# A change to a kernel

A Trainium2 kernel in raw Bass. Each change is traced through the code before it is run; then its result is given, and at the end why.

## The inputs

From the reference program:

~~~python
D_MODEL = 2048
BATCH = 1
SEQ = 256
DEPTH = 1
HEAD_DIM = 128
LRU_BLOCKS = 6
LRU_BD = 128
LRU_W = LRU_BLOCKS * LRU_BD
LRU_C = 8.0
CONV_W = 4
SWA_HEADS = 6
SWA_W = SWA_HEADS * HEAD_DIM
DILATED_PATTERNS = ((128, 1), (512, 4), (2048, 16))
SB_HEADS = 4
SB_W = SB_HEADS * HEAD_DIM
MIX_W = LRU_W + SWA_W + SB_W
IN_W = 2 * LRU_W + 3 * SWA_W + 3 * SB_W
Q_BLOCK = 128
REL_BUCKETS = 32
REL_MAX_DIST = 2048
PEER_HEADS = 8
PEER_NKEYS = 128
PEER_EXPERTS = PEER_NKEYS * PEER_NKEYS
PEER_DQ = 256
PEER_TOPK = 16
TOK_BLOCK = 128
NEG_INF = -1e30
EPS = 1e-6
kernel_name = "hybrid_lru_dilated_stickbreak_peer_block"
_drawn_inputs = setup_inputs
def setup_inputs(seed: int = 0) -> dict:
    key = jax.random.key(seed)
    ks = jax.random.split(key, 24)
    D = D_MODEL
    f32 = jnp.float32
    def nrm(k, shape, s):
        return jax.random.normal(k, shape, f32) * s
    u = jax.random.uniform(ks[13], (DEPTH, LRU_W), f32, minval=0.9, maxval=0.999)
    sig = u ** (1.0 / LRU_C)
    lam = jnp.log(sig) - jnp.log1p(-sig)
    return {
        "x": nrm(ks[0], (BATCH, SEQ, D), 1.0),
        "c": nrm(ks[1], (BATCH, D), 1.0),
        "w_mod": nrm(ks[2], (DEPTH, D, 6 * D), 0.5 * D ** -0.5),
        "b_mod": nrm(ks[3], (DEPTH, 6 * D), 0.02),
        "norm_mix": 1.0 + nrm(ks[4], (DEPTH, D), 0.02),
        "norm_ffn": 1.0 + nrm(ks[5], (DEPTH, D), 0.02),
        "w_in": nrm(ks[6], (DEPTH, D, IN_W), D ** -0.5),
        "conv_w": nrm(ks[7], (DEPTH, CONV_W, LRU_W), CONV_W ** -0.5),
        "conv_b": nrm(ks[8], (DEPTH, LRU_W), 0.02),
        "lru_w_rec": nrm(ks[9], (DEPTH, LRU_BLOCKS, LRU_BD, LRU_BD), LRU_BD ** -0.5),
        "lru_b_rec": nrm(ks[10], (DEPTH, LRU_W), 0.02),
        "lru_w_in": nrm(ks[11], (DEPTH, LRU_BLOCKS, LRU_BD, LRU_BD), LRU_BD ** -0.5),
        "lru_b_in": nrm(ks[12], (DEPTH, LRU_W), 0.02),
        "lru_lambda": lam,
        "rel_bias": nrm(ks[14], (REL_BUCKETS, SWA_HEADS), 0.1),
        "gnorm_lru": 1.0 + nrm(ks[15], (DEPTH, LRU_W), 0.02),
        "gnorm_swa": 1.0 + nrm(ks[16], (DEPTH, SWA_W), 0.02),
        "gnorm_sb": 1.0 + nrm(ks[17], (DEPTH, SB_W), 0.02),
        "w_out": nrm(ks[18], (DEPTH, MIX_W, D), MIX_W ** -0.5),
        "peer_wq": nrm(ks[19], (DEPTH, D, PEER_HEADS * PEER_DQ), D ** -0.5),
        "peer_subkeys": nrm(ks[20], (DEPTH, PEER_HEADS, 2, PEER_NKEYS, PEER_DQ // 2), (PEER_DQ // 2) ** -0.5),
        "peer_u": nrm(ks[21], (DEPTH, PEER_EXPERTS, D), D ** -0.5),
        "peer_v": nrm(ks[22], (DEPTH, PEER_EXPERTS, D), 1.0),
        "final_norm": 1.0 + nrm(ks[23], (D,), 0.02),
    }
def setup_inputs(seed=0):
    import zlib
    import numpy as np
    out = dict(_drawn_inputs(seed))
    spreads = {}
    factors = {'norm_mix': 3.73,
     'conv_b': 2.819,
     'lru_b_rec': 31.574,
     'lru_b_in': 24.613,
     'rel_bias': 3.337,
     'gnorm_lru': 96.27,
     'gnorm_swa': 99.625,
     'gnorm_sb': 124.255,
     'final_norm': 23.201,
     'norm_ffn': 18.718}
    for name, (base, spread) in spreads.items():
        noise = np.random.default_rng([zlib.crc32(name.encode()), seed]).standard_normal(out[name].shape)
        drawn = base * np.exp(spread * noise) if base else spread * noise
        out[name] = jnp.asarray(drawn.astype(out[name].dtype))
    for name, factor in factors.items():
        out[name] = (out[name] * factor).astype(out[name].dtype)
    return out
~~~

## The kernel

This version passes the check below. Parts that the changes do not touch are left out, as marked.

~~~python
from contextlib import ExitStack
import concourse.bass as bass
import numpy as np
from concourse import mybir
P = 128
F32 = mybir.dt.float32
F32R = mybir.dt.float32r
I32 = mybir.dt.int32
U32 = mybir.dt.uint32
ALU = mybir.AluOpType
ACT = mybir.ActivationFunctionType
AX = mybir.AxisListType
T = 256
TT = T // P
D = 2048
KD = D // P
EPS = 1e-6
LRU_N, SWA_H, SB_H = 6, 6, 4
CONV_W = 4
LRU_C = 8.0
HEAD_SCALE = 128.0 ** -0.5
PATTERNS = ((128, 1), (512, 4), (2048, 16))
BUCKETS, MAX_DIST = 32, 2048
NEG_INF = -1e30
TAKEN = -3.0e38
PEER_H, TOPK = 8, 16
HC = 2 * PEER_H
NB = 128
XA, QC, KC, VC, QB, KB, VB, GA, NZ = 0, 6, 10, 14, 18, 24, 30, 36, 42
N_OUT = NZ
N_WQ = N_OUT + KD
N_U = N_WQ + KD
W_RING = 4
N_SLAB = KD
# ... lines 35 to 38 left out
M_ALL = M_G2 + KD
M_RING0 = 6
M_RING = 4
M_MID = 24
GB = 2
FIRST = 12
EARLY = 20
LAG = 24
NV = NB // GB
assert LAG % (4 * GB) == 0
TAILS = LAG // GB // 4
V_TAIL = NV - 4 * TAILS + 2
GT = 4
TQ = 4
TW = T // TQ
SPREADS = T // GT
HOT_RING = 4
PAR = {}
# ... lines 57 to 62 left out
N_PAR = _at
CST = {"ident": (0, P), "iota": (P, P)}
N_CST = 2 * P
MIX = {"after": (0, P), "strict": (P, T), "bar": (P + T, T), "times": (P + 2 * T, T)}
N_MIX = P + 3 * T
N_SHIFT = T + P
class Steps:
    def __init__(self, engine, sem):
        self.engine, self.sem, self.n = engine, sem, 0
    def did(self, ins):
        ins.then_inc(self.sem, 1)
        self.n += 1
        return self.n
    def settle(self, n=None):
        self.engine.wait_ge(self.sem, self.n if n is None else n)
def hybrid_block(nc, xT, par, cst, mixc, shifts, relb, wmod, wst, lruw, subk, vtab, rel_dram, gates_dram, res_dram, out):
    ctx = ExitStack()
    with ctx:
        def sem(name):
            return ctx.enter_context(nc.semaphore(name))
        base = (nc.sbuf_base + 31) // 32 * 32
        size = (nc.sbuf_usable_end - base) // 4 - 8
        ctx.enter_context(nc.sbuf_tensor("slab", [P, size], F32))
        def at(name, kb, shape, dt=F32):
            assert kb * 256 + int(np.prod(shape)) <= size, name
            return nc.alloc_sbuf_tensor_at(name, [P, *shape], dt, offset=base + int(kb * 1024))
        par_sb = at("par_sb", 0, [N_PAR])
        cst_sb = at("cst_sb", 1, [N_CST])
        ones = at("ones", 2, [P])
        small = at("small", 2.5, [256])
        modv = at("modv", 3.5, [6, KD])
        coef = at("coef", 4, [2, KD])
        ms = at("ms", 4.25, [3, T])
        rstd = at("rstd", 7.25, [3, T])
# ... lines 97 to 157 left out
        yacc = at("yacc", 173.5, [D])
        gring = at("gring", 181.5, [2, TQ, GB, TW])
        praw = at("praw", 185.5, [2, GB, T])
        plo = at("plo", 185.5, [2, GB, T], F32R)
        phi = at("phi", 189.5, [2, GB, T], F32R)
        act_u = at("act_u", 193.5, [LAG, T])
        y0 = at("y0", 141.5, [D])
        res2 = at("res2", 109.5, [KD, T])
        squares3 = at("squares3", 61.5, [KD, T])
        ps = ctx.enter_context(nc.psum_tensor("ps", [P, 8, 512], F32))
        def banks(b, *shape):
            n = int(np.prod(shape))
            flat = ps[:, b:b + (n + 511) // 512, :].rearrange("p a b -> p (a b)")[:, 0:n]
            names = "abcd"[:len(shape)]
            if len(shape) == 1:
                return flat
            return flat.rearrange(f"p ({' '.join(names)}) -> p {' '.join(names)}",
                                  **{names[i]: shape[i] for i in range(1, len(shape))})
# ... lines 176 to 184 left out
        ps_so = banks(2, SWA_H, T)
        ps_ssq = [banks(5, 2, T)[:, 0], banks(5, 2, T)[:, 1], banks(6, T)]
        ps_sc = [banks(2 + i, TT, P) for i in range(4)]
        ps_spread = [banks(4 + i, GT, P) for i in range(HOT_RING)]
        ps_y0 = [banks(2 + i, 512) for i in range(4)]
        ps_y1 = [banks(6, 512), banks(7, 512)]
        def pcol(name, i=0, n=None):
            a, w = PAR[name]
            return par_sb[:, a + i:a + i + (w - i if n is None else n)]
        def mixcol(name, i=0):
            a, w = MIX[name]
            return mix_sb[:, a + i:a + w]
        ident, iota = cst_sb[:, 0:P], cst_sb[:, P:2 * P]
# ... lines 198 to 204 left out
        def mod_tile(m):
            if m < M_G1:
                slot = m % M_RING0
                return (mod_first[:, slot] if slot < 4 else mod_ring[slot - 4][:]), s_m0[slot], (m // M_RING0 + 1) * 16
            if m < M_G2:
                slot, turn = m % M_RING, (m - M_G1) // M_RING
            else:
                slot, turn = 2 + m % 2, (M_G2 - M_G1) // M_RING + (m - M_G2) // 2
            return mod_ring[slot][:], s_m[slot], (turn + 1) * 16
        def tile_of(tensor, i):
            return tensor[:, bass.ds(i, 1)].rearrange("p o t -> p (o t)")
# ... lines 216 to 226 left out
        s_sq, s_ssq, s_ms, s_root = sem("squared"), sem("square_sums"), sem("mean_squares"), sem("roots")
# ... lines 228 to 233 left out
        s_wmm, s_wev = sem("chunk_products"), sem("chunks_evacuated")
# ... lines 235 to 244 left out
        s_sqk = sem("x1_tiles_squared")
# ... lines 246 to 248 left out
        s_hot, s_gmm, s_gev = sem("one_hots"), sem("gates_spread"), sem("gates_staged")
        s_gst = [sem(f"gates_stored{q}") for q in range(TQ)]
        s_hhi, s_h1, s_h2 = sem("h_hi_tiles"), sem("h1_tiles"), sem("h2_tiles")
        s_whi, s_wlo, s_vhi, s_vlo = sem("w_hi_ready"), sem("w_lo_ready"), sem("v_hi_ready"), sem("v_lo_ready")
        s_pm, s_phi, s_plo = sem("weights_ready"), sem("weights_hi_ready"), sem("weights_lo_ready")
        s_y0mm, s_vmm, s_yadd = sem("y0_group_products"), sem("y1_products"), sem("y1_added")
        s_y0e, s_yt, s_x2, s_o, s_st = (sem("y0_evacuated"), sem("y_transposed"), sem("x2_tiles"), sem("out_tiles"),
                                        sem("out_stored"))
        block = ctx.enter_context(nc.Block())
        def stretch(engine, n0, n1, body, per=4):
            if n1 - n0 >= 2 * per:
                assert (n1 - n0) % per == 0
                with engine.Fori(0, (n1 - n0) // per) as i:
                    for j in range(per):
                        body((n0 + j) % per, i * per + (n0 + j), i, n0 + j)
            else:
                for n in range(n0, n1):
                    body(n % per, n, 0, n)
        def turns(i, n, ring, per=4):
            return i * (per // ring) + (n // ring + 1)
        @block.sync
        def _(sp):
# ... lines 271 to 276 left out
            def load_mod(m):
                tile, loaded, _ = mod_tile(m)
                sp.dma_start(tile, wmod[m]).then_inc(loaded, 16)
            def load_w(slot, n):
                sp.dma_start(wraw[:, slot], wst[bass.ds(n, 1)].rearrange("o p k c -> (o p) k c")).then_inc(s_w[slot], 16)
# ... lines 282 to 303 left out
            for m in range(M_G1 + M_MID + 2, M_G2):
                sp.wait_ge(s_modacc, m - M_RING + 1)
                load_mod(m)
            sp.wait_ge(s_wev, N_WQ)
            sp.dma_start(res_dram, res[:]).then_inc(s_spill, 16)
            for m in range(M_G2, M_ALL):
                sp.wait_ge(s_modacc, m - 1)
                load_mod(m)
            def load_v(j, n):
                sp.dma_start(vraw[:, j], vtab[bass.ds(n, 1)].rearrange("o p d -> (o p) d")).then_inc(s_v[j], 16)
            def load_g(half, n):
                sp.dma_start(gring[:, half].rearrange("p q b t -> p q (b t)"),
                             gates_dram[:, :, bass.ds(n * GB, GB), :].rearrange("q a b t -> a q (b t)")).then_inc(s_g[half], 16)
            lead = LAG + W_RING
            for g in range(2):
# ... lines 319 to 325 left out
                for j in range(GB):
                    load_v(g * GB + j, g * GB + j)
            def next_group(half, n):
                sp.wait_ge(s_pm, n - 1)
                load_g(half, n)
                sp.wait_ge(s_vmm, n * 4 - 4)
                for j in range(GB):
                    load_v(half * GB + j, n * GB + j)
# ... lines 334 to 340 left out
            def load_tail(slot, n):
                sp.dma_start(wraw[:, slot].rearrange("p k c -> p (k c)"),
                             vtab[bass.ds(n, 1)].rearrange("o p d -> (o p) d")).then_inc(s_w[slot], 16)
# ... lines 344 to 349 left out
            with sp.Fori(0, TAILS - 1) as i:
                for g in range(2):
                    n = V_TAIL - 2 + g
                    sp.wait_ge(s_pm, i * 4 + (n + 1))
                    load_g(g, i * 4 + (n + 2))
                    sp.wait_ge(s_vmm, i * 16 + (n + 1) * 4)
                    for j in range(GB):
                        load_v(g * GB + j, i * (4 * GB) + ((n + 4) * GB + j))
                for g in range(2):
                    n = V_TAIL + g
                    sp.wait_ge(s_pm, i * 4 + (n + 1))
                    load_g(g, i * 4 + (n + 2))
                    sp.wait_ge(s_vmm, i * 16 + (n + 1) * 4)
                    for j in range(GB):
                        load_tail((N_U + NB + g * GB + j) % W_RING, i * (4 * GB) + ((n + 4) * GB + j))
            for g in range(2):
                sp.wait_ge(s_pm, NV - 3 + g)
                load_g(g, NV - 2 + g)
        @block.tensor
        def _(pe):
            mm = nc.tensor.matmul
            flip = nc.tensor.transpose
            def three(dst, hi, lo, src_hi, src_lo, first, last):
                mm(dst, hi, src_hi, start=first, stop=False)
                mm(dst, hi, src_lo, start=False, stop=False)
                return mm(dst, lo, src_hi, start=False, stop=last)
            def chunk(j, n, i, k, src=hid, between=None, tiles=None, free=None):
                pe.wait_ge(s_wev, n - 1 if free is None else free)
                pe.wait_ge(s_w[j], turns(i, k, W_RING) * 16)
                for kk in range(KD):
                    if tiles:
                        pe.wait_ge(tiles[0], kk + 1)
                    r = mm(ps_w[k % 2], wraw[:, j, kk, :], src[:, kk, :], start=(kk == 0), stop=(kk == KD - 1))
                    if kk == KD - 1:
                        r.then_inc(s_wmm, 1)
                    if between:
                        between(kk)
            def sum_squares(dst, sq, tiles):
                for i, kk in enumerate(tiles):
                    r = mm(dst, ones[:], sq[:, kk, :], start=(i == 0), stop=(i == len(tiles) - 1))
                r.then_inc(s_ssq, 1)
            pe.wait_ge(s_ones, 1)
            pe.wait_ge(s_diag, 1)
# ... lines 393 to 395 left out
            for kk in range(KD):
                if kk % 4 == 0:
                    pe.wait_ge(s_sq, kk // 4 + 1)
                r = mm(banks(7, T), ones[:], squares0[:, kk, :], start=(kk == 0), stop=(kk == KD - 1))
            r.then_inc(s_ssq, 1)
            pe.wait_ge(s_relw, 1)
            pe.wait_ge(s_csrow, 1)
# ... lines 403 to 405 left out
            pe.wait_ge(s_relrow, 1)
            pe.wait_ge(s_ms, 1)
            for kk in range(N_SLAB):
                pe.wait_ge(s_w[kk % W_RING], (kk // W_RING + 1) * 16)
# ... lines 410 to 418 left out
            def turn_values(first, rounds):
                for g, (z0, h0) in enumerate(rounds):
                    for i in range(4):
                        tt, h = first[g][i]
                        r = flip(ps_vt[g][:, i, :], z[:, z0 + h, tt * P:(tt + 1) * P], ident)
                    r.then_inc(s_vt, 1)
# ... lines 425 to 494 left out
            def x1_square(tile, n, first=False, last=False):
                pe.wait_ge(s_sqk, n)
                r = mm(ps_ssq[2], ones[:], sq_ring[:, tile % 4, :], start=first, stop=last, skip_group_check=True)
                return r
            def out_chunk(j, n, i, k):
                chunk(j, n, i, k, tiles=(s_y,) if k == N_OUT else None)
                if k > N_OUT:
                    r = x1_square((k - N_OUT - 1) % 4, n - N_OUT, first=(k == N_OUT + 1 and isinstance(n, int)))
                    r.then_inc(s_ssq, 1)
# ... lines 504 to 510 left out
            def scores(hc):
                pe.wait_ge(s_wev, N_WQ + hc + 1)
                if hc >= 4:
                    pe.wait_ge(s_scr, hc - 3)
                for tt in range(TT):
                    r = mm(ps_sc[hc % 4][:, tt, :], qry[:, hc % 4, tt * P:(tt + 1) * P], subk_sb[:, hc, :],
                           start=True, stop=True)
                r.then_inc(s_sc, 1)
# ... lines 519 to 522 left out
            def h2_chunk(j, n, i, k):
                chunk(j, n, i, k, src=h32)
# ... lines 525 to 534 left out
            pe.wait_ge(s_pkr, 2)
            def spread(r_, n, first=False):
                pe.wait_ge(s_hot, n + 1)
                if not first:
                    pe.wait_ge(s_gev, n - (HOT_RING - 1))
                for t in range(GT):
                    r = mm(ps_spread[r_][:, t, :], hot_a[:, r_, t, :], hot_b[:, r_, t, :], start=True, stop=True)
                r.then_inc(s_gmm, 1)
            per = SPREADS // (EARLY - FIRST)
            def chunk_and_spreads(j, n, i, k):
                def between(kk):
                    if (kk + 1) % (KD // per) == 0:
                        m = (k - N_U - FIRST) * per + kk // (KD // per)
                        spread(m % HOT_RING, i * (4 * per) + m, first=(m < HOT_RING and isinstance(n, int)))
                chunk(j, n, i, k, src=h32, between=between)
# ... lines 550 to 552 left out
            def u_block(j, n, i, k):
                if k == N_U + EARLY:
                    pe.wait_ge(s_h, KD)
                pe.wait_ge(s_wlo, n - (N_U + EARLY - 1))
                pe.wait_ge(s_wev, n - 1)
                for kk in range(KD):
                    r = three(ps_w[k % 2], whi[:, j, kk, :], wlo[:, j, kk, :], h_hi[:, kk, :], h_lo[:, kk, :],
                              kk == 0, kk == KD - 1)
                r.then_inc(s_wmm, 1)
            for n in range(N_U + EARLY, N_U + LAG):
                u_block(n % 4, n, 0, n)
            v_ring = [(vhi[b], vlo[:, b]) for b in range(2 * GB)]
            w_ring = [tuple(w[:, (N_U + NB + b) % W_RING].rearrange("p k c -> p (k c)") for w in (whi, wlo))
                      for b in range(W_RING)]
            def v_group(half_, n, split, blocks, first=False, last=False):
                pe.wait_ge(s_plo, n + 1)
                for j in range(GB):
                    pe.wait_ge(split[0], split[1] + (j + 1))
                    wh, wl = phi[:, half_, j, 0:P], plo[:, half_, j, 0:P]
                    for u in range(4):
                        vh, vl = (v[:, u * 512:(u + 1) * 512] for v in blocks[j])
                        mm(ps_y0[u], wh, vh, start=(first and j == 0), stop=False, skip_group_check=True)
                        mm(ps_y0[u], wh, vl, start=False, stop=False, skip_group_check=True)
                        r = mm(ps_y0[u], wl, vh, start=False, stop=(last and j == GB - 1), skip_group_check=True)
                if last:
                    r.then_inc(s_y0mm, 1)
                for u in range(4):
                    if not (first and u < 2):
                        pe.wait_ge(s_yadd, n * 4 + (u - 1))
                    for j in range(GB):
                        wh, wl = phi[:, half_, j, P:T], plo[:, half_, j, P:T]
                        vh, vl = (v[:, u * 512:(u + 1) * 512] for v in blocks[j])
                        mm(ps_y1[u % 2], wh, vh, start=(j == 0), stop=False)
                        mm(ps_y1[u % 2], wh, vl, start=False, stop=False)
                        r = mm(ps_y1[u % 2], wl, vh, start=False, stop=(j == GB - 1))
                    r.then_inc(s_vmm, 1)
            def from_v(g, n, m, **kw):
                v_group(g, n, (s_vlo, m * GB), v_ring[g * GB:g * GB + GB], **kw)
            def from_w(g, n, m, **kw):
                v_group(g, n, (s_wlo, m - (N_U + EARLY)), w_ring[g * GB:g * GB + GB], **kw)
            loops = (NB - LAG) // (2 * GB)
            for g in range(2):
# ... lines 595 to 598 left out
            with pe.Fori(1, loops) as i:
                for g in range(2):
                    for j in range(GB):
                        n = N_U + LAG + g * GB + j
                        u_block(n % 4, i * (2 * GB) + n, i, n)
                    from_v(g, i * 2 + g, i * 2 + g)
            def turn(i, last=False):
                for g in range(2):
                    from_v(g, i * 4 + (V_TAIL - 2 + g), i * 2 + (V_TAIL - 2 + g))
                for g in range(2):
                    from_w(g, i * 4 + (V_TAIL + g), i * (2 * GB) + (N_U + NB + g * GB), last=(last and g == 1))
            with pe.Fori(0, TAILS - 1) as i:
                turn(i)
            turn(TAILS - 1, last=True)
            pe.wait_ge(s_y0e, 4)
            pe.wait_ge(s_yadd, NV * 4)
            for kk in range(KD):
                if kk >= 4:
                    pe.wait_ge(s_x2, kk - 3)
                flip(banks(kk % 4, TT, P)[:, 0, :], y0[:, kk * P:(kk + 1) * P], ident)
                flip(banks(kk % 4, TT, P)[:, 1, :], yacc[:, kk * P:(kk + 1) * P], ident).then_inc(s_yt, 1)
            for kk in range(KD):
                pe.wait_ge(s_sqk, KD + kk + 1)
                r = mm(banks(7, T), ones[:], squares3[:, kk, :], start=(kk == 0), stop=(kk == KD - 1))
                r.then_inc(s_ssq, 1)
        @block.scalar
        def _(act):
            A = nc.scalar.activation
            own = Steps(act, s_act)
            act.wait_ge(s_par, 16)
            A(csil, pcol("c"), ACT.Exp, scale=-1.0).then_inc(s_silu_e, 1)
            own.did(A(tiny[0], pcol("lam"), ACT.Abs))
            own.settle()
            A(tiny[1], tiny[0], ACT.Exp, scale=-1.0).then_inc(s_lam, 1)
            for q in range(4):
                act.wait_ge(s_x[q], 16)
                A(squares0[:, 4 * q:4 * q + 4], x0[:, 4 * q:4 * q + 4], ACT.Square).then_inc(s_sq, 1)
            act.wait_ge(s_csps, 1)
            A(csil_row[:], ps_csil.rearrange("p k c -> p (k c)"), ACT.Copy).then_inc(s_csrow, 1)
            def root(n, m):
                act.wait_ge(s_ms, n)
                A(ms[:, 0:m, :], ms[:, 0:m, :], ACT.Sqrt).then_inc(s_root, 1)
            root(1, 1)
            act.wait_ge(s_relps, 1)
            A(rel_rows[:], ps[:, 0:SWA_H, 0:N_SHIFT], ACT.Copy).then_inc(s_relrow, 1)
            def load_w(slot, n):
                act.dma_start(wraw[:, slot], wst[bass.ds(n, 1)].rearrange("o p k c -> (o p) k c")).then_inc(s_w[slot], 16)
            def multiplied(j, n, i, k):
                act.wait_ge(s_wmm, n + 1)
                load_w(j, n + 4)
            for kk in range(KD):
# ... lines 650 to 653 left out
                A(hid[:, kk, :], hid[:, kk, :], ACT.Identity, bias=modv[:, 0, kk:kk + 1],
                  scale=coef[:, 0, kk:kk + 1]).then_inc(s_h1, 1)
            for n in (N_SLAB - 3, N_SLAB - 2):
                multiplied(n % 4, n, 0, n)
            for n in range(N_SLAB):
                if n < N_SLAB - 2:
                    act.wait_ge(s_acc, n // 2 + 1)
                elif n == N_SLAB - 2:
                    multiplied((N_SLAB - 1) % 4, N_SLAB - 1, 0, N_SLAB - 1)
                A(z[:, n], ps_acc[n], ACT.Copy).then_inc(s_wev, 1)
            def evac(j, n, i, k):
                multiplied(j, n, i, k)
                A(tile_of(z, n if k < GA else n - GA), ps_w[k % 2], ACT.Copy).then_inc(s_wev, 1)
            stretch(act, 16, 18, evac)
            def values(first, m):
                for g in range(m):
                    act.wait_ge(s_vt, first + g + 1)
                    if first == 0:
                        A(vs[:, g, SWA_H:], ps_vt[g], ACT.Copy).then_inc(s_vev, 1)
                    elif g == 0:
                        A(vs[:, 0, 0:4], ps_vt[0], ACT.Copy).then_inc(s_vev, 1)
                    elif g == 1:
                        own.did(A(vs[:, 0, 4:6], ps_vt[1][:, 0:2], ACT.Copy))
                        A(vs[:, 1, 0:2], ps_vt[1][:, 2:4], ACT.Copy).then_inc(s_vev, 1)
                    else:
                        A(vs[:, 1, 2:6], ps_vt[2], ACT.Copy).then_inc(s_vev, 1)
# ... lines 680 to 737 left out
            def square_tile(j, n, i, k):
                multiplied(j, n, i, k)
                act.wait_ge(s_wev, n + 1)
                if not (isinstance(n, int) and n < N_OUT + 4):
                    act.wait_ge(s_ssq, n - (N_OUT + 4) + 1 + 4)
                A(sq_ring[:, (k - N_OUT) % 4, :], tile_of(res, n - N_OUT), ACT.Square).then_inc(s_sqk, 1)
# ... lines 744 to 753 left out
            def score_out(hc):
                act.wait_ge(s_sc, hc + 1)
                A(score[:, :, hc, :], ps_sc[hc % 4], ACT.Copy).then_inc(s_scr, 1)
# ... lines 757 to 763 left out
            def gelu(n, k, b):
                act.wait_ge(s_wmm, n + 1)
                A(tile_of(act_u, b % LAG), ps_w[k % 2], ACT.Gelu_apprx_tanh).then_inc(s_wev, 1)
            def early_gelu(b):
                n = N_U + b
                multiplied(n % 4, n, 0, n)
                gelu(n, n, b)
# ... lines 771 to 782 left out
            def w_hi(j, n, i, k):
                act.wait_ge(s_w[j], turns(i, k, W_RING) * 16)
                A(whi[:, j], wraw[:, j], ACT.Copy).then_inc(s_whi, 1)
# ... lines 786 to 802 left out
            def v_hi(b, i, m):
                act.wait_ge(s_v[b], i * 16 + (m + 1) * 16)
                A(vhi[b], vraw[:, b], ACT.Copy).then_inc(s_vhi, 1)
            def p_hi(half_, n):
                act.wait_ge(s_pm, n + 1)
                A(phi[:, half_], praw[:, half_], ACT.Copy).then_inc(s_phi, 1)
# ... lines 809 to 817 left out
            p_hi(0, 0)
            def ahead(g, i, u_next=True):
                n = i * 2 + g
                if u_next:
                    for j in range(GB):
                        k = N_U + LAG + GB + g * GB + j
                        w_hi(k % 4, 0, i, k)
                k = LAG + g * GB
                gelu(i * (2 * GB) + (N_U + k), k, i * (2 * GB) + k)
                for j in range(GB):
                    k = (g + 1) * GB + j
                    v_hi(k % 4, i, k // 4)
                p_hi(1 - g, n + 1)
                k = LAG + g * GB + 1
                gelu(i * (2 * GB) + (N_U + k), k, i * (2 * GB) + k)
# ... lines 833 to 838 left out
            def v_next(g, i, n, m):
                for j in range(GB):
                    v_hi(g * GB + j, i, m)
                p_hi(g, n)
            def w_next(g, i):
                for j in range(GB):
                    k = N_U + NB + g * GB + j
                    w_hi(k % 4, 0, i, k)
                p_hi(g, i * 4 + (V_TAIL + g))
# ... lines 848 to 853 left out
            v_next(1, 0, NV - 3, turn + TAILS - 1)
            w_next(0, TAILS - 1)
            w_next(1, TAILS - 1)
            act.wait_ge(s_y0mm, 1)
            for u in range(4):
                A(y0[:, u * 512:(u + 1) * 512], ps_y0[u], ACT.Copy).then_inc(s_y0e, 1)
            act.wait_ge(s_vmm, NV * 4)
            for kk in range(KD):
                act.wait_ge(s_x2, kk + 1)
                A(squares3[:, kk, :], res2[:, kk, :], ACT.Square).then_inc(s_sqk, 1)
            root(4, 1)
        @block.vector
        def _(dve):
            V = nc.vector
            own = Steps(dve, s_dve)
            def mean_root(srcs, sums, n, each=None):
                dve.wait_ge(s_ssq, sums)
                for i, (src, width) in enumerate(srcs):
                    r = V.tensor_scalar(ms[:, i, :], src, 1.0 / width, EPS, ALU.mult, ALU.add)
                    if i < len(srcs) - 1:
                        own.did(r)
                own.settle()
                r.then_inc(s_ms, 1)
                dve.wait_ge(s_root, n)
                for i in range(len(srcs)):
                    own.did(V.reciprocal(rstd[:, i, :], ms[:, i, :]))
                    if each:
                        own.settle()
                        each(i)
                own.settle()
            V.memset(ones[:], 1.0).then_inc(s_ones, 1)
            dve.wait_ge(s_silu_e, 1)
            own.did(V.tensor_scalar(csil, csil, 1.0, None, ALU.add)); own.settle()
# ... lines 887 to 889 left out
            V.tensor_tensor(diag[:], ident.unsqueeze(1).to_broadcast([P, KD, P]),
                            csil.unsqueeze(2).to_broadcast([P, KD, P]), ALU.mult).then_inc(s_diag, 1)
            own.did(V.tensor_scalar(scale1, pcol("b_mod", KD, KD), 1.0, None, ALU.add))
            def add_mods(m0, m1):
                for m in range(m0, m1):
                    tile, loaded, count = mod_tile(m)
                    dve.wait_ge(loaded, count)
                    V.scalar_tensor_tensor(tile, tile, 1.0, csil_row[:], ALU.mult, ALU.mult,
                                           accum_out=mod_sum[:, m:m + 1]).then_inc(s_modacc, 1)
            def part_done(part, m0):
                dve.wait_ge(s_modacc, m0 + KD)
                V.tensor_tensor(modv[:, part, :], mod_sum[:, m0:m0 + KD], pcol("b_mod", part * KD, KD),
                                ALU.add).then_inc(s_modv, 1)
            dve.wait_ge(s_lam, 1)
            e, s_, s2, acc = tiny[1], tiny[2], tiny[3], tiny[4]
# ... lines 905 to 931 left out
            def h_lower(hi, shift, base):
                for kk in range(KD):
                    dve.wait_ge(s_hhi, base + kk + 1)
                    V.scalar_tensor_tensor(h_lo[:, kk, :], hid[:, kk, :], modv[:, shift, kk:kk + 1],
                                           hi[:, kk, :].bitcast(F32), ALU.add, ALU.subtract).then_inc(s_h, 1)
# ... lines 937 to 959 left out
            def strict(w):
                return mixcol("strict")[:, 0:w].unsqueeze(1).to_broadcast([P, SB_H, w])
# ... lines 962 to 987 left out
            def swa_shift(i, l, src, width):
                dve.wait_ge(s_sl, i + 1)
                V.scalar_tensor_tensor(l[:], src, HEAD_SCALE, relbias[:, :, T - width:T], ALU.mult,
                                       ALU.add).then_inc(s_slr, 1)
                dve.wait_ge(s_slr, i + 1)
                top = stat[:, 8 * i:8 * i + SWA_H]
                own.did(V.tensor_reduce(top, l[:], AX.X, ALU.max)); own.settle()
                V.tensor_tensor(l[:], l[:], top.unsqueeze(2).to_broadcast([P, SWA_H, width]),
                                ALU.subtract).then_inc(s_sm, 1)
            def swa_probs(i, l, width):
                dve.wait_ge(s_se, i + 1)
                times = mixcol("times", T - width).unsqueeze(1).to_broadcast([P, SWA_H, width])
                own.did(V.tensor_tensor(l[:], l[:], times, ALU.mult)); own.settle()
                tot = stat[:, 16 + 8 * i:16 + 8 * i + SWA_H]
                own.did(V.tensor_reduce(tot, l[:], AX.X, ALU.add)); own.settle()
                own.did(V.reciprocal(tot, tot)); own.settle()
                V.tensor_tensor(l[:], l[:], tot.unsqueeze(2).to_broadcast([P, SWA_H, width]), ALU.mult).then_inc(s_sp, 1)
# ... lines 1005 to 1016 left out
            def y_tiles(mixer):
                for kk in range(*((0, 6), (6, 12), (12, 16))[mixer]):
                    src = hid[:, kk, :] if kk < 12 else yc[:, kk - 12, :]
                    V.scalar_tensor_tensor(hid[:, kk, :], src, pcol("gnorm", kk, 1), rstd[:, mixer, :], ALU.mult,
                                           ALU.mult).then_inc(s_y, 1)
            mean_root([(ps_ssq[0], 768), (ps_ssq[1], 768), (ps_ssq[2], 512)], 4, 2, y_tiles)
            def x1_tile(j, n, i, k):
                dve.wait_ge(s_wmm, n + 1)
                if k == N_OUT:
                    dve.wait_ge(s_res, 16)
                x_ = tile_of(res, n - N_OUT)
                V.scalar_tensor_tensor(x_, ps_w[k % 2], modv[:, 2, bass.ds(n - N_OUT, 1)], x_, ALU.mult,
                                       ALU.add).then_inc(s_wev, 1)
                m = M_G1 + M_MID + (k - N_OUT) * 3 // 2
                add_mods(m, M_G1 + M_MID + (k - N_OUT + 1) * 3 // 2)
# ... lines 1032 to 1066 left out
            for tt in range(TT):
# ... lines 1068 to 1093 left out
                own.did(V.reciprocal(tot, tot)); own.settle()
                V.tensor_tensor(gate, gate, tot.unsqueeze(2).to_broadcast(tri), ALU.mult).then_inc(s_pk, 1)
            dve.wait_ge(s_pkr, 2)
            def one_hots(r_, n, first=False):
                if not first:
                    dve.wait_ge(s_gmm, n - (HOT_RING - 1))
                V.tensor_tensor(hot_a[:, r_], iota.unsqueeze(1).to_broadcast([P, GT, P]),
                                picks[:, 0, bass.ds(n * GT, GT)].unsqueeze(2).to_broadcast([P, GT, P]), ALU.is_equal)
                for t in range(GT):
                    b, g = (picks[:, i, bass.ds(n * GT + t, 1)] for i in (1, 2))
                    r = V.tensor_scalar(hot_b[:, r_, t, :], iota, b, g, ALU.is_equal, ALU.mult)
                r.then_inc(s_hot, 1)
# ... lines 1106 to 1110 left out
            def w_lo(j, n):
                dve.wait_ge(s_whi, n - (N_U + EARLY - 1))
                V.tensor_tensor(wlo[:, j], wraw[:, j], whi[:, j].bitcast(F32), ALU.subtract).then_inc(s_wlo, 1)
            def v_lo(b, n):
                dve.wait_ge(s_vhi, n + 1)
                V.tensor_tensor(vlo[:, b], vraw[:, b], vhi[b].bitcast(F32), ALU.subtract).then_inc(s_vlo, 1)
            def p_mul(half_, n, first=False):
                dve.wait_ge(s_g[half_], (n - half_) * 8 + 16)
                for j in range(GB):
                    b = n * GB + j
                    r = V.tensor_tensor(praw[:, half_, j].rearrange("p (q t) -> p q t", q=TQ),
                                        tile_of(act_u, b % LAG).rearrange("p (q t) -> p q t", q=TQ),
                                        gring[:, half_, :, j, :], ALU.mult)
                r.then_inc(s_pm, 1)
            def p_lo(half_, n):
                dve.wait_ge(s_phi, n + 1)
                V.tensor_tensor(plo[:, half_], praw[:, half_], phi[:, half_].bitcast(F32),
                                ALU.subtract).then_inc(s_plo, 1)
# ... lines 1129 to 1131 left out
            for n in range(N_U + LAG, N_U + LAG + GB):
                w_lo(n % 4, n)
            dve.wait_ge(s_wev, N_U + GB)
            p_mul(0, 0)
            v_lo(0, 0)
            v_lo(1, 1)
            p_lo(0, 0)
            def add_y(n):
                for u in range(4):
                    dve.wait_ge(s_vmm, n * 4 + (u + 1))
                    y_ = yacc[:, u * 512:(u + 1) * 512]
                    if not isinstance(n, int) or n:
                        dve.wait_ge(s_yadd, n * 4 + (u - 3))
                    V.tensor_tensor(y_, y_, ps_y1[u % 2], ALU.add).then_inc(s_yadd, 1)
            def ahead(g, i, u_next=True, v_next=True):
                n = i * 2 + g
                if u_next:
                    for j in range(GB):
                        k = N_U + LAG + GB + g * GB + j
                        w_lo(k % 4, i * (2 * GB) + k)
                if v_next:
                    p_mul(1 - g, n + 1)
                    for j in range(GB):
                        k = (g + 1) * GB + j
                        v_lo(k % 4, i * (2 * GB) + k)
                    p_lo(1 - g, n + 1)
                add_y(n)
# ... lines 1159 to 1166 left out
            def v_next(g, n, m):
                p_mul(g, n)
                for j in range(GB):
                    v_lo(g * GB + j, m * GB + j)
                p_lo(g, n)
                add_y(n - 1)
            def w_next(g, n, m):
                p_mul(g, n)
                for j in range(GB):
                    w_lo((N_U + NB + g * GB + j) % 4, m + j)
                p_lo(g, n)
                add_y(n - 1)
            with dve.Fori(0, TAILS - 1) as i:
                v_next(1, i * 4 + (V_TAIL - 1), i * 2 + (V_TAIL - 1))
                for g in range(2):
                    w_next(g, i * 4 + (V_TAIL + g), i * 4 + (N_U + NB + g * GB))
                v_next(0, i * 4 + (V_TAIL + 2), i * 2 + V_TAIL)
            v_next(1, NV - 3, V_TAIL - 1 + 2 * (TAILS - 1))
            for g in range(2):
                w_next(g, NV - 2 + g, N_U + NB + 4 * (TAILS - 1) + g * GB)
            add_y(NV - 1)
            dve.wait_ge(s_back, 16)
            for kk in range(KD):
                dve.wait_ge(s_yt, kk + 1)
                V.scalar_tensor_tensor(res2[:, kk, :], banks(kk % 4, T), modv[:, 5, kk:kk + 1], res2[:, kk, :], ALU.mult,
                                       ALU.add).then_inc(s_x2, 1)
            mean_root([(banks(7, T), D)], 4 + 2 * KD, 4)
            for kk in range(KD):
                V.scalar_tensor_tensor(res2[:, kk, :], res2[:, kk, :], pcol("final_norm", kk, 1), rstd[:, 0, :],
                                       ALU.mult, ALU.mult).then_inc(s_o, 1)
        @block.gpsimd
        def _(pool):
            pool.wait_ge(s_relrow, 1)
            pool.dma_start(rel_dram.rearrange("h (p e) -> p h e", p=P), rel_rows[:]).then_inc(s_reld, 16)
            pool.wait_ge(s_reld, 16)
            pool.dma_start(relbias[:], rel_dram[:, P - 1:P - 1 + P * (N_SHIFT - 1)].rearrange(
                "h (p e) -> p h e", p=P)[:, :, 0:T]).then_inc(s_relt, 16)
            pool.wait_ge(s_spill, 16)
            pool.wait_ge(s_vmm, (NV - 2) * 4)
            pool.dma_start(res2[:], res_dram).then_inc(s_back, 16)
            for q in range(4):
                pool.wait_ge(s_o, 4 * q + 4)
                pool.dma_start(out[:, 4 * q:4 * q + 4], res2[:, 4 * q:4 * q + 4]).then_inc(s_st, 16)
            pool.wait_ge(s_st, 64)
def t5_bucket(dist):
    exact = BUCKETS // 2
    large = exact + (np.log(np.maximum(dist, 1) / exact) / np.log(MAX_DIST / exact) * (BUCKETS - exact)).astype(np.int32)
    return np.where(dist < exact, dist, np.minimum(large, BUCKETS - 1))
def constants():
    p = np.arange(P)[:, None]
    cst = np.zeros((P, N_CST + N_MIX), np.float32)
    def put(name, value):
        a, w = CST[name] if name in CST else (N_CST + MIX[name][0], MIX[name][1])
        cst[:, a:a + w] = value
# ... lines 1221 to 1231 left out
def kernel(x, c, w_mod, b_mod, norm_mix, norm_ffn, w_in, conv_w, conv_b, lru_w_rec, lru_b_rec, lru_w_in, lru_b_in,
# ... lines 1233 to 1236 left out
    A = np.asarray
    def cols(v):
        return A(v).reshape(-1, P).T
# ... lines 1240 to 1243 left out
    def chunks(w):
        return A(w).reshape(KD, P, -1, P).transpose(2, 1, 0, 3)
# ... lines 1246 to 1251 left out
    first = np.stack([wm[1], wm[0]], axis=1).reshape(2 * KD, P, D)
# ... lines 1253 to 1266 left out
    arrays = {k: np.ascontiguousarray(v) for k, v in arrays.items()}
    nc = bacc.Bacc("TRN2", target_bir_lowering=False, num_devices=1, dynamic_dma_scratch_size=4096)
    aps = {k: nc.dram_tensor(k, v.shape, mybir.dt.from_np(v.dtype), kind="ExternalInput").ap() for k, v in arrays.items()}
    gates = nc.dram_tensor("gates_dram", (TQ, P, NB, TW), F32, kind="Internal").ap()
    rel = nc.dram_tensor("rel_dram", (SWA_H, P * N_SHIFT), F32, kind="Internal").ap()
    kept = nc.dram_tensor("x1_dram", (P, KD, T), F32, kind="Internal").ap()
    out = nc.dram_tensor("out", (P, KD, T), F32, kind="ExternalOutput").ap()
    hybrid_block(nc, **aps, rel_dram=rel, gates_dram=gates, res_dram=kept, out=out)
    r = run_bass_kernel_spmd(nc, [arrays], core_ids=[0])
    y = r.results[0]["out"]
    return y.transpose(1, 0, 2).reshape(D, T).T.reshape(1, T, D)
~~~

## The check

Each version is built for the chip and then run in the instruction-level simulator with its race detector on. The run must end, and the outputs must be finite and agree with the reference within bounds. A version can fail by a data race, a semaphore race, a deadlock, NaN or inf, wrong values, a read of memory that it has not written, or a refusal by the build. The simulator fills memory that was never written with NaN and refuses most reads of bytes that still belong to an earlier tile.

## Change 1, to the kernel above

~~~diff
--- before.py
+++ after.py
@@ -164,6 +164,7 @@
         y0 = at("y0", 141.5, [D])
         res2 = at("res2", 109.5, [KD, T])
         squares3 = at("squares3", 61.5, [KD, T])
+        xs = at("xs", 45.5, [KD, T])
         ps = ctx.enter_context(nc.psum_tensor("ps", [P, 8, 512], F32))
         def banks(b, *shape):
             n = int(np.prod(shape))
@@ -188,6 +189,8 @@
         ps_spread = [banks(4 + i, GT, P) for i in range(HOT_RING)]
         ps_y0 = [banks(2 + i, 512) for i in range(4)]
         ps_y1 = [banks(6, 512), banks(7, 512)]
+        ps_end = ps_y1 + [banks(0, 512), banks(1, 512)]
+        ps_yt = banks(2, KD, P)
         def pcol(name, i=0, n=None):
             a, w = PAR[name]
             return par_sb[:, a + i:a + i + (w - i if n is None else n)]
@@ -252,8 +255,8 @@
         s_whi, s_wlo, s_vhi, s_vlo = sem("w_hi_ready"), sem("w_lo_ready"), sem("v_hi_ready"), sem("v_lo_ready")
         s_pm, s_phi, s_plo = sem("weights_ready"), sem("weights_hi_ready"), sem("weights_lo_ready")
         s_y0mm, s_vmm, s_yadd = sem("y0_group_products"), sem("y1_products"), sem("y1_added")
-        s_y0e, s_yt, s_x2, s_o, s_st = (sem("y0_evacuated"), sem("y_transposed"), sem("x2_tiles"), sem("out_tiles"),
-                                        sem("out_stored"))
+        s_y0e, s_yt, s_x2, s_xs, s_o, s_st = (sem("y0_evacuated"), sem("y_transposed"), sem("x2_quarters"), sem("x2_scaled"),
+                                              sem("out_quarters"), sem("out_stored"))
         block = ctx.enter_context(nc.Block())
         def stretch(engine, n0, n1, body, per=4):
             if n1 - n0 >= 2 * per:
@@ -365,6 +368,11 @@
             for g in range(2):
                 sp.wait_ge(s_pm, NV - 3 + g)
                 load_g(g, NV - 2 + g)
+            for half in range(TT):
+                for q in range(2):
+                    sp.wait_ge(s_o, 4 * half + 2 * q + 2)
+                    sp.dma_start(out[:, half, 8 * q:8 * q + 8], xs[:, 8 * q:8 * q + 8, half * P:(half + 1) * P]).then_inc(s_st, 16)
+            sp.wait_ge(s_st, 16 * 2 * TT)
         @block.tensor
         def _(pe):
             mm = nc.tensor.matmul
@@ -564,7 +572,7 @@
             v_ring = [(vhi[b], vlo[:, b]) for b in range(2 * GB)]
             w_ring = [tuple(w[:, (N_U + NB + b) % W_RING].rearrange("p k c -> p (k c)") for w in (whi, wlo))
                       for b in range(W_RING)]
-            def v_group(half_, n, split, blocks, first=False, last=False):
+            def first_half(half_, n, split, blocks, first=False, last=False):
                 pe.wait_ge(s_plo, n + 1)
                 for j in range(GB):
                     pe.wait_ge(split[0], split[1] + (j + 1))
@@ -576,16 +584,20 @@
                         r = mm(ps_y0[u], wl, vh, start=False, stop=(last and j == GB - 1), skip_group_check=True)
                 if last:
                     r.then_inc(s_y0mm, 1)
+            def second_half(half_, n, blocks, u, dst):
+                for j in range(GB):
+                    wh, wl = phi[:, half_, j, P:T], plo[:, half_, j, P:T]
+                    vh, vl = (v[:, u * 512:(u + 1) * 512] for v in blocks[j])
+                    mm(dst, wh, vh, start=(j == 0), stop=False)
+                    mm(dst, wh, vl, start=False, stop=False)
+                    r = mm(dst, wl, vh, start=False, stop=(j == GB - 1))
+                r.then_inc(s_vmm, 1)
+            def v_group(half_, n, split, blocks, first=False):
+                first_half(half_, n, split, blocks, first=first)
                 for u in range(4):
                     if not (first and u < 2):
                         pe.wait_ge(s_yadd, n * 4 + (u - 1))
-                    for j in range(GB):
-                        wh, wl = phi[:, half_, j, P:T], plo[:, half_, j, P:T]
-                        vh, vl = (v[:, u * 512:(u + 1) * 512] for v in blocks[j])
-                        mm(ps_y1[u % 2], wh, vh, start=(j == 0), stop=False)
-                        mm(ps_y1[u % 2], wh, vl, start=False, stop=False)
-                        r = mm(ps_y1[u % 2], wl, vh, start=False, stop=(j == GB - 1))
-                    r.then_inc(s_vmm, 1)
+                    second_half(half_, n, blocks, u, ps_y1[u % 2])
             def from_v(g, n, m, **kw):
                 v_group(g, n, (s_vlo, m * GB), v_ring[g * GB:g * GB + GB], **kw)
             def from_w(g, n, m, **kw):
@@ -602,24 +614,47 @@
                         n = N_U + LAG + g * GB + j
                         u_block(n % 4, i * (2 * GB) + n, i, n)
                     from_v(g, i * 2 + g, i * 2 + g)
-            def turn(i, last=False):
+            def turn_from_v(i):
                 for g in range(2):
                     from_v(g, i * 4 + (V_TAIL - 2 + g), i * 2 + (V_TAIL - 2 + g))
+            with pe.Fori(0, TAILS - 1) as i:
+                turn_from_v(i)
                 for g in range(2):
-                    from_w(g, i * 4 + (V_TAIL + g), i * (2 * GB) + (N_U + NB + g * GB), last=(last and g == 1))
-            with pe.Fori(0, TAILS - 1) as i:
-                turn(i)
-            turn(TAILS - 1, last=True)
+                    from_w(g, i * 4 + (V_TAIL + g), i * (2 * GB) + (N_U + NB + g * GB))
+            turn_from_v(TAILS - 1)
+            ends = [w_ring[g * GB:g * GB + GB] for g in range(2)]
+            for g in range(2):
+                m = (TAILS - 1) * (2 * GB) + (N_U + NB + g * GB)
+                first_half(g, NV - 2 + g, (s_wlo, m - (N_U + EARLY)), ends[g], last=(g == 1))
+            for u in range(4):
+                pe.wait_ge(s_yadd, (NV - 2) * 4 + (u - 1))
+                second_half(0, NV - 2, ends[0], u, ps_y1[u % 2])
             pe.wait_ge(s_y0e, 4)
-            pe.wait_ge(s_yadd, NV * 4)
             for kk in range(KD):
-                if kk >= 4:
-                    pe.wait_ge(s_x2, kk - 3)
-                flip(banks(kk % 4, TT, P)[:, 0, :], y0[:, kk * P:(kk + 1) * P], ident)
-                flip(banks(kk % 4, TT, P)[:, 1, :], yacc[:, kk * P:(kk + 1) * P], ident).then_inc(s_yt, 1)
-            for kk in range(KD):
-                pe.wait_ge(s_sqk, KD + kk + 1)
-                r = mm(banks(7, T), ones[:], squares3[:, kk, :], start=(kk == 0), stop=(kk == KD - 1))
+                r = flip(ps_yt[:, kk, :], y0[:, kk * P:(kk + 1) * P], ident)
+                if kk % 4 == 3:
+                    r.then_inc(s_yt, 1)
+            def turn_second(u):
+                pe.wait_ge(s_yadd, (NV - 1) * 4 + (u + 1))
+                pe.wait_ge(s_x2, u + 1)
+                for kk in range(4 * u, 4 * u + 4):
+                    r = flip(ps_yt[:, kk, :], yacc[:, kk * P:(kk + 1) * P], ident)
+                r.then_inc(s_yt, 1)
+            pe.wait_ge(s_wev, N_U + NB)
+            for u in range(4):
+                if u < 2:
+                    pe.wait_ge(s_yadd, (NV - 1) * 4 + (u - 1))
+                if u == 3:
+                    turn_second(0)
+                second_half(1, NV - 1, ends[1], u, ps_end[u])
+            for u in range(1, 4):
+                turn_second(u)
+            for half in range(TT):
+                for kk in range(KD):
+                    if kk % 4 == 0:
+                        pe.wait_ge(s_sqk, KD + 4 * half + kk // 4 + 1)
+                    r = mm(ps_y1[half][:, 0:P], ones[:], squares3[:, kk, half * P:(half + 1) * P], start=(kk == 0),
+                           stop=(kk == KD - 1))
                 r.then_inc(s_ssq, 1)
         @block.scalar
         def _(act):
@@ -857,11 +892,29 @@
             act.wait_ge(s_y0mm, 1)
             for u in range(4):
                 A(y0[:, u * 512:(u + 1) * 512], ps_y0[u], ACT.Copy).then_inc(s_y0e, 1)
-            act.wait_ge(s_vmm, NV * 4)
-            for kk in range(KD):
-                act.wait_ge(s_x2, kk + 1)
-                A(squares3[:, kk, :], res2[:, kk, :], ACT.Square).then_inc(s_sqk, 1)
-            root(4, 1)
+            def x2_square(half, u):
+                act.wait_ge(s_x2, 4 * half + u + 1)
+                A(squares3[:, 4 * u:4 * u + 4, half * P:(half + 1) * P], res2[:, 4 * u:4 * u + 4, half * P:(half + 1) * P],
+                  ACT.Square).then_inc(s_sqk, 1)
+            def x2_scale(half, u):
+                for kk in range(4 * u, 4 * u + 4):
+                    r = A(xs[:, kk, half * P:(half + 1) * P], res2[:, kk, half * P:(half + 1) * P], ACT.Copy,
+                          scale=pcol("final_norm", kk, 1))
+                r.then_inc(s_xs, 1)
+            for u in range(4):
+                x2_square(0, u)
+            x2_scale(0, 0)
+            x2_scale(0, 1)
+            for u in range(4):
+                x2_square(1, u)
+                if u < 2:
+                    x2_scale(0, 2 + u)
+            for half in range(TT):
+                act.wait_ge(s_ms, 4 + half)
+                A(ms[:, half, 0:P], ms[:, half, 0:P], ACT.Sqrt).then_inc(s_root, 1)
+                if half == 0:
+                    for u in range(4):
+                        x2_scale(1, u)
         @block.vector
         def _(dve):
             V = nc.vector
@@ -1136,13 +1189,15 @@
             v_lo(0, 0)
             v_lo(1, 1)
             p_lo(0, 0)
+            def add_sum(n, u, src):
+                dve.wait_ge(s_vmm, n * 4 + (u + 1))
+                y_ = yacc[:, u * 512:(u + 1) * 512]
+                if not isinstance(n, int) or n:
+                    dve.wait_ge(s_yadd, n * 4 + (u - 3))
+                V.tensor_tensor(y_, y_, src, ALU.add).then_inc(s_yadd, 1)
             def add_y(n):
                 for u in range(4):
-                    dve.wait_ge(s_vmm, n * 4 + (u + 1))
-                    y_ = yacc[:, u * 512:(u + 1) * 512]
-                    if not isinstance(n, int) or n:
-                        dve.wait_ge(s_yadd, n * 4 + (u - 3))
-                    V.tensor_tensor(y_, y_, ps_y1[u % 2], ALU.add).then_inc(s_yadd, 1)
+                    add_sum(n, u, ps_y1[u % 2])
             def ahead(g, i, u_next=True, v_next=True):
                 n = i * 2 + g
                 if u_next:
@@ -1184,16 +1239,30 @@
             v_next(1, NV - 3, V_TAIL - 1 + 2 * (TAILS - 1))
             for g in range(2):
                 w_next(g, NV - 2 + g, N_U + NB + 4 * (TAILS - 1) + g * GB)
-            add_y(NV - 1)
+            def x2_quarter(half, u):
+                dve.wait_ge(s_yt, 4 * half + u + 1)
+                for kk in range(4 * u, 4 * u + 4):
+                    x_ = res2[:, kk, half * P:(half + 1) * P]
+                    r = V.scalar_tensor_tensor(x_, ps_yt[:, kk, :], modv[:, 5, kk:kk + 1], x_, ALU.mult, ALU.add)
+                r.then_inc(s_x2, 1)
             dve.wait_ge(s_back, 16)
-            for kk in range(KD):
-                dve.wait_ge(s_yt, kk + 1)
-                V.scalar_tensor_tensor(res2[:, kk, :], banks(kk % 4, T), modv[:, 5, kk:kk + 1], res2[:, kk, :], ALU.mult,
-                                       ALU.add).then_inc(s_x2, 1)
-            mean_root([(banks(7, T), D)], 4 + 2 * KD, 4)
-            for kk in range(KD):
-                V.scalar_tensor_tensor(res2[:, kk, :], res2[:, kk, :], pcol("final_norm", kk, 1), rstd[:, 0, :],
-                                       ALU.mult, ALU.mult).then_inc(s_o, 1)
+            x2_quarter(0, 0)
+            for u in range(3):
+                x2_quarter(0, u + 1)
+                add_sum(NV - 1, u, ps_end[u])
+            x2_quarter(1, 0)
+            add_sum(NV - 1, 3, ps_end[3])
+            for u in range(1, 4):
+                x2_quarter(1, u)
+            for half in range(TT):
+                dve.wait_ge(s_ssq, 4 + KD + half)
+                V.tensor_scalar(ms[:, half, 0:P], ps_y1[half][:, 0:P], 1.0 / D, EPS, ALU.mult, ALU.add).then_inc(s_ms, 1)
+                dve.wait_ge(s_root, 4 + half)
+                own.did(V.reciprocal(rstd[:, half, 0:P], ms[:, half, 0:P])); own.settle()
+                for u in range(4):
+                    dve.wait_ge(s_xs, 4 * half + u + 1)
+                    x_ = xs[:, 4 * u:4 * u + 4, half * P:(half + 1) * P]
+                    V.tensor_tensor(x_, x_, rstd[:, half:half + 1, 0:P].to_broadcast([P, 4, P]), ALU.mult).then_inc(s_o, 1)
         @block.gpsimd
         def _(pool):
             pool.wait_ge(s_relrow, 1)
@@ -1204,10 +1273,6 @@
             pool.wait_ge(s_spill, 16)
             pool.wait_ge(s_vmm, (NV - 2) * 4)
             pool.dma_start(res2[:], res_dram).then_inc(s_back, 16)
-            for q in range(4):
-                pool.wait_ge(s_o, 4 * q + 4)
-                pool.dma_start(out[:, 4 * q:4 * q + 4], res2[:, 4 * q:4 * q + 4]).then_inc(s_st, 16)
-            pool.wait_ge(s_st, 64)
 def t5_bucket(dist):
     exact = BUCKETS // 2
     large = exact + (np.log(np.maximum(dist, 1) / exact) / np.log(MAX_DIST / exact) * (BUCKETS - exact)).astype(np.int32)
@@ -1270,8 +1335,8 @@
     gates = nc.dram_tensor("gates_dram", (TQ, P, NB, TW), F32, kind="Internal").ap()
     rel = nc.dram_tensor("rel_dram", (SWA_H, P * N_SHIFT), F32, kind="Internal").ap()
     kept = nc.dram_tensor("x1_dram", (P, KD, T), F32, kind="Internal").ap()
-    out = nc.dram_tensor("out", (P, KD, T), F32, kind="ExternalOutput").ap()
+    out = nc.dram_tensor("out", (P, TT, KD, P), F32, kind="ExternalOutput").ap()
     hybrid_block(nc, **aps, rel_dram=rel, gates_dram=gates, res_dram=kept, out=out)
     r = run_bass_kernel_spmd(nc, [arrays], core_ids=[0])
     y = r.results[0]["out"]
-    return y.transpose(1, 0, 2).reshape(D, T).T.reshape(1, T, D)
+    return y.transpose(2, 0, 1, 3).reshape(D, T).T.reshape(1, T, D)
~~~

### Trace

**Step 1. The hunks in order.**
- `xs` is added at 45.5 KB, 16 KB long, ending at 61.5 where `squares3` begins.
- `ps_end` is banks 6, 7, 0, 1. `ps_yt` is `banks(2, KD, P)`, 2048 fp32, banks 2 to 5.
- `s_xs` is new. `s_x2` and `s_o` now count quarters.
- SP stores `xs` per half and quarter pair on `s_o` and waits for `s_st` at 64.
- PE: `v_group` is split into `first_half` and `second_half`. Groups 62 and 63 run both first halves, then the second halves interleaved with transposes. The closing square sums go into `ps_y1[half][:, 0:P]`.
- ACT: squares, scaled copies into `xs`, and a root per half.
- DVE: `add_sum`, `x2_quarter`, and a mean, reciprocal and multiply per half.
- Pool loses its stores. `out` becomes (P, TT, KD, P) and the host transpose follows.

**Step 2. Numbers.** NV = 64, TAILS = 3, V_TAIL = 54, N_U = 74, N_U + NB = 202. `turn_from_v(2)` runs groups 60 and 61; the ends are groups 62 and 63. Since 202 % 4 = 2, `ends[0]` uses w slots 2 and 3, and `ends[1]` uses slots 0 and 1.

**Step 3. Do the split first halves overtake anything?** `first_half(1, 63)` needs `s_plo` at 64. DVE raises it in `w_next(1, ...)` before `add_y(62)`, so there is no cycle. `p_mul(1, 63)` overwrites `praw`/`plo` half 1, last read by group 61. `add_y(61)` in `w_next(0, ...)` waits for `s_vmm` 248 first, which closes this. ACT writes `phi[1]` only after `s_pm` 64, which is later still.

**Step 4. y0.** `s_y0mm` rises on the last matmul of `first_half(1, 63)`. The skill's TensorE page says matmuls complete in program order, so banks 2 to 5 are final when ACT copies them. PE waits for `s_y0e` 4 before its transposes overwrite those banks.

**Step 5. Second halves.** Group 62, u = 0 waits for `s_yadd` 247, which is group 61's read of bank 6 at u = 2; u = 1 waits for 248, its read of bank 7. Group 63 waits for 251 and 252 in the same way. u = 2 and 3 use banks 0 and 1 after `s_wev` 202, the last gelu. The definition of `ps_w` is left out, so its banks are not shown here.

**Step 6. Can the interleaving deadlock?** DVE reads first-half quarters 0 and 1, then `add_sum(63, 0)` needs `s_vmm` 253, given by PE at u = 0. PE does u = 1 and u = 2, then `turn_second(0)` waits for `s_yadd` 253 and `s_x2` 1; both arrive. PE then does u = 3. DVE's `x2_quarter(1, 0)` needs `s_yt` 5, given by `turn_second(0)`, and `add_sum(63, 3)` needs `s_vmm` 256. `turn_second(3)` needs `s_yadd` 256 and `s_x2` 4. Every wait is fed. Each `ps_yt` quarter is exactly one bank, and the `s_x2` wait protects its second filling.

**Step 7. SBUF places.** `res2` is loaded after `s_vmm` 248, when group 61, the last v group, has finished. `squares3` and `xs` are now written before group 63's second half is over. The offsets of `whi`, `wlo`, `h_hi` and `h_lo` are in omitted lines, so overlap with slots 0 and 1 cannot be decided.

**Step 8. Squares into the last sums.** ACT adds eight increments to `s_sqk` above KD = 16. PE waits for 17 to 20 in half 0 and 21 to 24 in half 1, in ACT's issue order. Banks 6 and 7 were last read by adds covered by `s_yadd` 256. The PE side is therefore ordered.

**Step 9. Does DVE wait for the finished sum?** The DVE line is `dve.wait_ge(s_ssq, 4 + KD + half)`, so 20 and 21. What does `s_ssq` hold before the end phase? In the passing kernel, the end loop had `r.then_inc(s_ssq, 1)` inside `for kk in range(KD)`, giving 16 increments, and DVE waited for 4 + 2 * KD = 36. That kernel ended, so at least 20 increments came before it. The printed parts agree: `mean_root(..., 4, 2)` accounts for 4, and the x1 tiles give one each, as the `s_ssq` wait in `square_tile` counts them. Some of those lines are omitted, but the bound of 20 does not depend on them.

In the new loop the increment stands once per half. The sum of half 0 makes the count at least 21, that of half 1 at least 22. The wait for 20 is already met before PE begins half 0. The wait for 21 is met by half 0's sum, not half 1's.

**Step 10. Does another wait give the order?** For half 0, DVE has just issued `x2_quarter(1, 3)`, having waited for `s_yt` 8, which PE raises before the sums start. Then comes `V.tensor_scalar(ms[:, half, 0:P], ps_y1[half][:, 0:P], ...)`, a read of bank 6. PE writes bank 6 under `s_sqk` 17 to 20, all raised by ACT from first-half quarters. None of these depends on the DVE read, and DVE waits for nothing that follows the writes. The two are unordered on the same bytes, quadrants included. The skill's PSUM page makes a TensorE write beside a VectorE read of one bank a collision. Half 1 repeats this in bank 7: DVE can pass at 21 while PE is still accumulating.

**Step 11. The rest of the tail.** `s_ms` had 3 earlier increments, so 4 and 5 are exact, and `s_root` likewise. `s_xs` reaches 8 in the order (half, u). `x2_scale(1, u)` comes after half 0's root, which depends only on `s_ms` 4, so there is no cycle. DVE multiplies `xs` after `s_xs`, and SP waits for `s_o` 2, 4, 6, 8. The host transpose (2, 0, 1, 3) puts (half, token) last after (KD, P) only if the axes are half = 1, KD = 2, P = 0, token = 3: it yields (KD, P, half, token), which is right.

**Step 12. Weighing.** The `s_ssq` threshold is one too low for both halves. On every schedule the bank 6 read lacks an order with the sum's writes, so a race detector should report it. A stale sum would also spoil values, but that comes later in the checks. The undecided overlap in step 7 would be the same class. The forecast is a data race on `ps_y1`.

Verdict before the run: it fails with a data race (chance of passing: 4 in 100).

### Result

The version failed with a data race.

~~~text
PsumBankConflict: PSUM bank conflict (core 0): DVE READ(ps) and the earlier PE WRITE(ps) both use PSUM bank 6, partitions 0-31, and nothing orders them: the earlier instruction is PE instruction #10256 and engine DVE is only synchronized with PE instructions through #10246.
Prior Instruction I-4352 :  PE Matmult out=[dt.float32@ps_set+3072:[[4096, 128], [1, 128]]] in=[dt.float32@squares3_132_set+2304:[[4096, 128], [1, 128]], dt.float32@ones_51_set:[[128, 128], [1, 128]]] start_tensor_calc=False stop_tensor_calc=False tile_size=(128, 128) tile_position=(0, 0) 
Current Instruction I-7655 : DVE TensorScalarPtr wait:S[square_sums]>=20 out=[dt.float32@ms_55_set:[[768, 128], [1, 128]]] in=[dt.float32@ps_set+3072:[[4096, 128], [1, 128]], 0.00048828125, 0.000001] op0=AluOpType.mult reverse0=False op1=AluOpType.add reverse1=False apply_transpose=False is_tensor_scalar_addr=False is_scalar_tensor_tensor=False is_tensor_tensor_scan=False negate_second_output=False  update:S[mean_squares]++1
~~~

## Trying a fix

Steps 9 and 10 found this fault. The current instruction is DVE's mean on bank 6, waiting for `square_sums` >= 20; the prior one is a closing PE matmul reading `squares3`. The repair must wait for one more increment per half: 21, then 22.

~~~diff
--- before.py
+++ after.py
@@ -1256,5 +1256,5 @@
                 x2_quarter(1, u)
             for half in range(TT):
-                dve.wait_ge(s_ssq, 4 + KD + half)
+                dve.wait_ge(s_ssq, 5 + KD + half)
                 V.tensor_scalar(ms[:, half, 0:P], ps_y1[half][:, 0:P], 1.0 / D, EPS, ALU.mult, ALU.add).then_inc(s_ms, 1)
                 dve.wait_ge(s_root, 4 + half)
~~~

The old end made 16 increments towards 36, so 20 came before it; 21 and 22 then mean exactly the two finished sums, and PE reaches both without needing DVE's means, so no deadlock arises. The remaining risk is step 7: `xs`, or part of `squares3`, may overlap operands still read by group 63, whose offsets are left out. The remaining counts check out, so a pass is likely. Chance of passing: 86 in 100.

The patched version passed the check.

The run confirms that one more increment per half orders DVE's reads after the sums; the patched version was not run on a chip. The patch cures the fault and adds no more order than each mean needs. It gives up only the early read, which was the fault, and keeps both halves' overlap. Some of the 20 earlier increments stand in left-out lines; the pass bears the count out.

## Why change 1 failed

A wait for a count orders a reader after a sum only if the count cannot be reached before that sum's last matmul completes. The rule rests on how counting semaphores work. PE raises `s_ssq` in program order here, so each threshold must be at least the value standing before that sum plus the sum's own increment, and no more than the count that can be reached without the reader.

Before the change one wait, for `4 + 2 * KD`, stood at the total after the last per-tile increment, so the single mean came after the whole sum.

The Trainium skill's PSUM page says a TensorE write beside a VectorE read of one bank and quadrant raises `PSUM_COLLISION` and mostly gives the reader wrong data. If the read comes first, the mean is computed from an unfinished or old sum. A chip would be harmed (not run).

The trace in hindsight. Steps 9 and 10 decided it, and they hold. Step 9 drew on partly left-out increments, but its lower bound did not need them, and the message confirms the wait.

Steps 5 and 7 left open the banks of `ps_w` and the overlap of `squares3` and `xs` with split buffers, because definitions are left out. The patched version keeps those places and passed, so they do not fail this check. The half 1 shortfall named in step 10 was not reported by itself; the patched line raises both thresholds together.

To carry over. When a change moves a `then_inc` out of a per-tile loop to once per group, recount the semaphore's value before each group and make its reader wait for a count that only the increment on the group's last instruction can complete. A threshold equal to the earlier total does not order the reader after the new group.
